# A change to a kernel

A Trainium2 kernel in Tile. Each change is traced through the code before it is run; then its result is given, and at the end why.

## The inputs

From the reference program:

~~~python
D_MODEL = 1024
BATCH = 1
SEQ = 512
DEPTH = 2
N_A_LAYERS = DEPTH // 2
N_B_LAYERS = DEPTH - N_A_LAYERS
CHUNK = 128
A_WIDTH = D_MODEL
A_GROUPS = 8
A_GROUP_DIM = A_WIDTH // A_GROUPS
HEAD_DIM = 64
N_Q_HEADS = D_MODEL // HEAD_DIM
N_KV_HEADS = 4
GQA_GROUP = N_Q_HEADS // N_KV_HEADS
WINDOW = 128
BLOCK = 128
D_FF = 2816
CONV_WIDTH = 3
PLE_DIM = 256
EPS = 1e-6
kernel_name = "yoco_gmlp_swa_sink_hybrid"
_drawn_inputs = setup_inputs
def setup_inputs(seed: int = 0) -> dict:
    key = jax.random.key(seed)
    ks = jax.random.split(key, 26)
    f32 = jnp.float32
    def nrm(k, shape, scale):
        return jax.random.normal(k, shape, f32) * scale
    def gain(k, shape):
        return 1.0 + 0.02 * jax.random.normal(k, shape, f32)
    d = D_MODEL
    return {
        "x": nrm(ks[0], (BATCH, SEQ, d), 1.0),
        "p": nrm(ks[1], (DEPTH, BATCH, SEQ, PLE_DIM), 1.0),
        "norm_mix": gain(ks[2], (DEPTH, d)),
        "norm_ffn": gain(ks[3], (DEPTH, d)),
        "norm_ple": gain(ks[4], (DEPTH, d)),
        "norm_kv": gain(ks[5], (d,)),
        "norm_final": gain(ks[6], (d,)),
        "a_w_in": nrm(ks[7], (N_A_LAYERS, d, 2 * A_WIDTH), d ** -0.5),
        "a_norm_v": gain(ks[8], (N_A_LAYERS, A_WIDTH)),
        "a_w_s": nrm(ks[9], (N_A_LAYERS, A_GROUPS, CHUNK, CHUNK), CHUNK ** -0.5),
        "a_b_s": 1.0 + nrm(ks[10], (N_A_LAYERS, A_GROUPS, CHUNK), 0.02),
        "a_w_out": nrm(ks[11], (N_A_LAYERS, A_WIDTH, d), A_WIDTH ** -0.5),
        "w_kv": nrm(ks[12], (d, 2 * N_KV_HEADS * HEAD_DIM), d ** -0.5),
        "b_w_q": nrm(ks[13], (N_B_LAYERS, d, N_Q_HEADS * HEAD_DIM), d ** -0.5),
        "b_sinks": nrm(ks[14], (N_B_LAYERS, N_Q_HEADS), 0.5),
        "b_w_o": nrm(ks[15], (N_B_LAYERS, N_Q_HEADS * HEAD_DIM, d), (N_Q_HEADS * HEAD_DIM) ** -0.5),
        "f_w_up": nrm(ks[16], (DEPTH, d, 2 * D_FF), d ** -0.5),
        "f_conv_w": nrm(ks[17], (DEPTH, CONV_WIDTH, 2 * D_FF), CONV_WIDTH ** -0.5),
        "f_conv_b": nrm(ks[18], (DEPTH, 2 * D_FF), 0.01),
        "f_w_down": nrm(ks[19], (DEPTH, D_FF, d), D_FF ** -0.5),
        "ple_w_in": nrm(ks[20], (DEPTH, PLE_DIM, d), PLE_DIM ** -0.5),
        "ple_w_gate": nrm(ks[21], (DEPTH, d, d), d ** -0.5),
        "ple_b_gate": nrm(ks[22], (DEPTH, d), 0.01),
    }
def setup_inputs(seed=0):
    import zlib
    import numpy as np
    out = dict(_drawn_inputs(seed))
    spreads = {}
    factors = {'norm_mix': 3.428,
     'norm_ffn': 3.746,
     'norm_ple': 64.0,
     'norm_kv': 8.0,
     'norm_final': 7.486,
     'a_norm_v': 7.98,
     'a_b_s': 5.419,
     'b_sinks': 22.768,
     'f_conv_b': 7.294,
     'ple_b_gate': 64.0}
    for name, (base, spread) in spreads.items():
        noise = np.random.default_rng([zlib.crc32(name.encode()), seed]).standard_normal(out[name].shape)
        drawn = base * np.exp(spread * noise) if base else spread * noise
        out[name] = __import__('jax').numpy.asarray(drawn.astype(out[name].dtype))
    for name, factor in factors.items():
        out[name] = (out[name] * factor).astype(out[name].dtype)
    return out
~~~

## The kernel

This version passes the check below. Lines that stand in the diff are not repeated here, as marked.

~~~python
from contextlib import ExitStack
import concourse.bass as bass
import concourse.tile as tile
from concourse import mybir
from concourse._compat import with_exitstack
from concourse.masks import make_identity
F32 = mybir.dt.float32
F32R = mybir.dt.float32r
AF = mybir.ActivationFunctionType
ALU = mybir.AluOpType
P = 128
D = 1024
S = 512
KD = D // P
NC = S // P
FF = 2816
NJ = FF // P
PARTS = [(0, 8), (8, 15), (15, 22)]
SLOTS = 9
HEADS = 16
HD = 64
GROUPS = 4
# ... lines 23 to 28 stand in the diff
    ("norm_mix", 2 * KD), ("norm_ffn", 2 * KD), ("norm_ple", 2 * KD), ("norm_kv", KD),
    ("norm_final", KD), ("a_norm_v", KD), ("conv_w", 2 * 3 * 2 * NJ), ("conv_b", 2 * 2 * NJ),
    ("ple_b_gate", 2 * KD),
]:
    VEC[_name] = _at
    _at += _n
# ... lines 35 to 40 stand in the diff
    const = ctx.enter_context(tc.tile_pool(name="const", bufs=1))
    hp = ctx.enter_context(tc.tile_pool(name="hp", bufs=1))
    xp = ctx.enter_context(tc.tile_pool(name="xp", bufs=1))
    ap = ctx.enter_context(tc.tile_pool(name="arena", bufs=1))
# ... lines 45 to 58 stand in the diff
    def plan_ffn(l):
        for i, (j0, j1) in enumerate(PARTS):
            if i == 0:
                plan_cols(t["w_up"][l], j1, KD)
            else:
                plan_cols(t["w_up"][l, j0 + 1 : j1], j1 - j0 - 1, KD)
# ... lines 65 to 99 stand in the diff
            src = raws[i][:, lo : lo + n]
            nc.scalar.copy(wh[:, :n], src)
            nc.vector.tensor_sub(wl[:, :n], src, wh[:, :n].bitcast(F32))
            ready[u] = (wh, wl, n)
            state["unit"] += 1
    def take():
        u = state["next"]
# ... lines 107 to 114 stand in the diff
            parts += [(wh, wl, j * cols) for j in range(n // cols)]
        assert len(parts) == kk
        return parts
    def mm3(ps, parts, xs, c0, n=P, first=True, last=True):
        for k, ((wh, wl, off), (xh, xl)) in enumerate(zip(parts, xs)):
            a, b = off + c0, off + c0 + n
            st = first and k == 0
            en = last and k == len(parts) - 1
# ... lines 123 to 170 stand in the diff
    def split(src, hi, lo):
        nc.scalar.copy(hi, src)
        nc.vector.tensor_sub(lo, src, hi.bitcast(F32))
    def xtiles(pool, pre, tags):
        res = []
        for k in range(KD):
            hi = pool.tile([P, S], F32R, tag=f"{tags}h{k}", name=f"{pre}h{k}")
            lo = pool.tile([P, S], F32R, tag=f"{tags}l{k}", name=f"{pre}l{k}")
            res.append((hi, lo))
        return res
    class Norm:
        def __init__(self, name, gains):
# ... lines 183 to 191 stand in the diff
                self.acc = sq
            else:
# ... lines 194 to 199 stand in the diff
            std = tp.tile([P, S], F32, tag="sq", name=f"{self.name}std")
            nc.scalar.activation(std, ps, AF.Sqrt, bias=eps)
            r = tp.tile([P, S], F32, tag="rstd", name=f"{self.name}rstd")
            nc.vector.reciprocal(r, std)
            return r
        def rstd_tok(self):
            ps = psum(f"{self.name}mst")
            for c in range(NC):
                nc.tensor.matmul(ps[:, c : c + 1], self.acc[:, c * P : (c + 1) * P], ones[:, 0:1],
                                 start=True, stop=True)
            std = tp.tile([P, NC], F32, tag="stdt", bufs=1, name=f"{self.name}stdt")
            nc.scalar.activation(std, ps[:, :NC], AF.Sqrt, bias=eps)
# ... lines 212 to 217 stand in the diff
        for c in range(4):
            parts = chunk(256, kk)
            for j in range(2):
                m = 2 * c + j
                ps = psum(f"d{m}")
                mm3(ps, parts, xs, j * P)
                nc.vector.tensor_add(h[m], h[m], ps)
                if norm is not None:
                    norm.take(m)
    def ffn(l, norm, nxt):
        xs = norm.xs[0][0]
        rstds = []
        def up(j):
            parts = chunk(256, KD)
            cs = []
            for s in range(2):
                ps = psum(f"up{j}_{s}")
                mm3(ps, parts, xs, s * P)
                if not rstds:
                    rstds.append(norm.rstd())
                hs = tp.tile([P, S], F32, tag="hs", name=f"hs{j}_{s}")
                nc.vector.tensor_mul(hs, ps, rstds[0])
                col = s * NJ + j
                cw = [v("conv_w", (l * 3 + i) * 2 * NJ + col) for i in range(3)]
                c = tp.tile([P, S], F32, tag=f"c{s}", name=f"c{j}_{s}")
                nc.scalar.activation(c, hs, AF.Identity, bias=v("conv_b", l * 2 * NJ + col), scale=cw[2])
                nc.vector.scalar_tensor_tensor(c[:, 1:], hs[:, : S - 1], cw[1], c[:, 1:], op0=ALU.mult, op1=ALU.add)
                nc.vector.scalar_tensor_tensor(c[:, 2:], hs[:, : S - 2], cw[0], c[:, 2:], op0=ALU.mult, op1=ALU.add)
                cs.append(c)
            a = tp.tile([P, S], F32, tag="sg", name=f"a{j}")
            nc.scalar.activation(a, cs[0], AF.Silu)
            nc.vector.tensor_mul(a, a, cs[1])
            hi = ap.tile([P, S], F32R, tag=f"ah{j % SLOTS}", name=f"ah{j}")
            lo = ap.tile([P, S], F32R, tag=f"al{j % SLOTS}", name=f"al{j}")
            split(a, hi, lo)
            return hi, lo
        act = [up(0)]
        pe = None
        for i, (j0, j1) in enumerate(PARTS):
            act += [up(j) for j in range(j0 + 1, j1)]
            last = j1 == NJ
            if last:
                pe = ple_in(l)
            nact = [] if last else [up(j1)]
            dense_add(act, j1 - j0, nxt if last else None)
            act = nact
        return pe
    def ple_in(l):
        pw = chunk(S, 2)
        px = [(a[:, o : o + S], b[:, o : o + S]) for a, b, o in pw]
        pe = []
        for c in range(2):
            parts = chunk(256, 4)
            for q in range(2):
                pq = mp.tile([P, 2, S], F32, tag=f"m{2 * c + q}", name=f"pe{c}_{q}")
                for j in range(2):
                    ps = psum(f"pin{c}_{q}_{j}")
                    mm3(ps, parts[2 * q : 2 * q + 2], px, j * P)
                    nc.scalar.copy(pq[:, j, :], ps)
                    pe.append(pq[:, j, :])
        return pe
    def ple(l, norm, nxt, pe):
        xs = norm.xs[0][0]
        rstd = None
        for c in range(4):
            parts = chunk(256, KD)
            for j in range(2):
                m = 2 * c + j
                ps = psum(f"gate{m}")
                mm3(ps, parts, xs, j * P)
                if rstd is None:
                    rstd = norm.rstd()
                z = tp.tile([P, S], F32, tag="hs", name=f"z{m}")
                nc.vector.tensor_mul(z, ps, rstd)
                sg = tp.tile([P, S], F32, tag="sg", name=f"gs{m}")
                nc.scalar.activation(sg, z, AF.Sigmoid, bias=v("ple_b_gate", l * KD + m))
                nc.vector.tensor_mul(sg, sg, pe[m])
# ... lines 295 to 316 stand in the diff
    nc.vector.reciprocal(rv, rv)
    for c in range(NC):
        nc.vector.tensor_scalar_mul(zv[c], zv[c], rv[:, c : c + 1])
    us = []
    for c in range(4):
        parts = chunk(256, KD)
        for j in range(2):
            m = 2 * c + j
            ps = psum(f"u{m}")
            mm3(ps, parts, xs, j * P)
            z = tp.tile([P, S], F32, tag="hs", name=f"uz{m}")
            nc.vector.tensor_mul(z, ps, rstd)
            u = tp.tile([P, S], F32, tag="sg", name=f"u{m}")
            nc.scalar.activation(u, z, AF.Gelu_apprx_tanh)
            sp = psum(f"s{m}")
            for b in range(NC):
                nc.tensor.matmul(sp[:, b * P : (b + 1) * P], zv[b][:, m * P : (m + 1) * P], wsT[:, m, :],
                                 start=True, stop=True)
            s = tp.tile([P, S], F32, tag="c0", name=f"s{m}")
            nc.vector.scalar_tensor_tensor(
                s.rearrange("p (b t) -> p b t", b=NC), sp.rearrange("p (b t) -> p b t", b=NC), v("a_norm_v", m),
                bS[:, m : m + 1, :].to_broadcast([P, NC, P]), op0=ALU.mult, op1=ALU.add)
            nc.vector.tensor_mul(u, u, s)
            hi = ap.tile([P, S], F32R, tag=f"ah{m}", name=f"ush{m}")
            lo = ap.tile([P, S], F32R, tag=f"al{m}", name=f"usl{m}")
            split(u, hi, lo)
            us.append((hi, lo))
    nf = Norm("nf0", [(xp, "x", gain("norm_ffn", 0))])
    dense_add(us, KD, nf)
    npl = Norm("np0", [(xp, "x", gain("norm_ple", 0))])
    pe = ffn(0, nf, npl)
# ... lines 348 to 457 stand in the diff
    def rows(w):
        return w.reshape(w.shape[0] // P, P, w.shape[1]).transpose(1, 0, 2)
    def cols(w, n=256):
        r = rows(w)
        return r.reshape(P, r.shape[1], -1, n).transpose(2, 0, 1, 3).reshape(w.shape[1] // n, P, -1)
    def per_feature(x):
        return x.reshape(-1, P).T
    o = {}
    o["xT"] = a["x"][0].T.reshape(KD, P, S)
    o["pT"] = np.stack([rows(a["p"][l, 0].T) for l in range(2)])
    o["vec"] = np.concatenate(
        [per_feature(a[n]) for n in ("norm_mix", "norm_ffn", "norm_ple", "norm_kv", "norm_final", "a_norm_v",
                                     "f_conv_w", "f_conv_b", "ple_b_gate")], axis=1)
    o["wsT"] = a["a_w_s"][0].transpose(2, 0, 1)
    o["b_s"] = a["a_b_s"][0].reshape(-1)
    o["sinks"] = a["b_sinks"][0]
    o["w_u"] = cols(a["a_w_in"][0][:, :D])
    o["w_v"] = cols(a["a_w_in"][0][:, D:])
    o["w_out"] = cols(a["a_w_out"][0])
    up = []
    for l in range(2):
        w = a["f_w_up"][l]
        g, u = (rows(x).reshape(P, KD, NJ, P) for x in (w[:, :FF], w[:, FF:]))
        up.append(np.stack([g, u], axis=3).transpose(2, 0, 1, 3, 4).reshape(NJ, P, -1))
    o["w_up"] = np.stack(up)
    o["w_down"] = np.stack([cols(a["f_w_down"][l]) for l in range(2)])
    o["w_pin"] = np.stack([cols(a["ple_w_in"][l]).reshape(2, 2, P, -1).transpose(0, 2, 1, 3).reshape(2, P, -1)
                           for l in range(2)])
    o["w_gate"] = np.stack([cols(a["ple_w_gate"][l]) for l in range(2)])
    o["w_kv"] = cols(a["w_kv"])
    o["w_q"] = cols(a["b_w_q"][0])
    o["w_o"] = cols(a["b_w_o"][0])
    return {k: np.ascontiguousarray(x) for k, x in o.items()}
def kernel(**inputs):
    import numpy as np
    import concourse.bacc as bacc
    from concourse.bass_utils import run_bass_kernel_spmd
    nc = bacc.Bacc("TRN2", target_bir_lowering=False, num_devices=1)
    arrays, args = {}, {}
    for name, a in _layout(inputs).items():
        arrays[f"in_{name}"] = a
        args[name] = nc.dram_tensor(f"in_{name}", a.shape, mybir.dt.from_np(a.dtype), kind="ExternalInput").ap()
    out = nc.dram_tensor("out_0", (KD, P, S), F32, kind="ExternalOutput").ap()
    with tile.TileContext(nc) as tc:
        tile_yoco(tc, args, out)
    r = run_bass_kernel_spmd(nc, [arrays], core_ids=[0])
    y = np.asarray(r.results[0]["out_0"])
    return np.ascontiguousarray(y.reshape(D, S).T).reshape(1, S, D)
~~~

## The check

Each version is built for the chip and then run in the instruction-level simulator with its race detector on. The run must end, and the outputs must be finite and agree with the reference within bounds. A version can fail by a data race, a semaphore race, a deadlock, NaN or inf, wrong values, a read of memory that it has not written, or a refusal by the build. The simulator fills memory that was never written with NaN and refuses most reads of bytes that still belong to an earlier tile. Tile gives a tile its slot at its first write; tiles of one tag take their slots in the order in which the code first writes them, while other ready work may be reordered; a deadlock over slots is found when the kernel is built.

## Change 1, to the kernel above

~~~diff
--- before.py
+++ after.py
@@ -23,6 +23,7 @@
 GQ = HEADS // GROUPS
 EPS = 1e-6
 FAR = 1e37
+FILL = {2: (1, 0), 3: (1, 1), 5: (2, 0), 7: (2, 1), 9: (3, 0), 11: (3, 1)}
 VEC = {}
 _at = 0
 for _name, _n in [
@@ -35,6 +36,7 @@
 NVEC = _at
 UNIT = 1024
 WBUFS = 4
+FIRST = [(0, 2), (2, 4), (4, 8)]
 @with_exitstack
 def tile_yoco(ctx: ExitStack, tc: tile.TileContext, t, out: bass.AP):
     nc = tc.nc
@@ -45,14 +47,18 @@
     wp = ctx.enter_context(tc.tile_pool(name="wp", bufs=1))
     mp = ctx.enter_context(tc.tile_pool(name="mp", bufs=1))
     tp = ctx.enter_context(tc.tile_pool(name="tp", bufs=2))
-    mmp = ctx.enter_context(tc.tile_pool(name="mmp", bufs=4, space=bass.MemoryType.PSUM))
-    scp = ctx.enter_context(tc.tile_pool(name="scp", bufs=1, space=bass.MemoryType.PSUM))
+    mmp = ctx.enter_context(tc.tile_pool(name="mmp", bufs=8, space=bass.MemoryType.PSUM))
     def psum(name):
         return mmp.tile([P, S], F32, tag="mm", name=name)
     pieces = []
-    def plan(ap_, n, cols, keep=False):
-        m = n if n <= UNIT else (n // cols + 1) // 2 * cols
-        pieces.append((ap_, n, [(0, m), (m, n - m)] if m < n else [(0, n)], keep))
+    def plan(ap_, n, cols, own=None):
+        if own and len(own) > 1:
+            m = n // len(own)
+            cuts = [(q * m, m) for q in range(len(own))]
+        else:
+            m = n if n <= UNIT else (n // cols + 1) // 2 * cols
+            cuts = [(0, m), (m, n - m)] if m < n else [(0, n)]
+        pieces.append((ap_, n, cuts, own))
     def plan_cols(w, n_chunks, kk, cols=256, k0=0):
         for c in range(n_chunks):
             plan(w[c, :, k0 * cols : (k0 + kk) * cols], kk * cols, cols)
@@ -65,35 +71,49 @@
             if i + 1 < len(PARTS):
                 plan_cols(t["w_up"][l, j1 : j1 + 1], 1, KD)
             else:
-                plan(t["pT"][l], 2 * S, S, keep=True)
+                plan(t["pT"][l], 2 * S, S, own=[(mp, "m4", "m5")])
                 plan_cols(t["w_pin"][l], 2, 4)
             plan_cols(t["w_down"][l], 4, j1 - j0, k0=j0)
-    plan_cols(t["w_v"], 4, KD)
+    for k0, k1 in FIRST:
+        plan(t["w_v"][0, :, k0 * 256 : k1 * 256], (k1 - k0) * 256, 256)
+    plan_cols(t["w_v"][1:], 3, KD)
     plan_cols(t["w_u"], 4, KD)
     plan_cols(t["w_out"], 4, KD)
     plan_ffn(0)
     plan_cols(t["w_gate"][0], 4, KD)
-    plan_cols(t["w_kv"], 2, KD)
-    plan_cols(t["w_q"], 4, KD)
+    plan_cols(t["w_kv"][0:1], 1, KD)
+    plan_cols(t["w_q"][0:1], 1, KD)
+    plan_cols(t["w_kv"][1:2], 1, KD)
+    plan_cols(t["w_q"][1:4], 3, KD)
     plan_cols(t["w_o"], 4, KD)
     plan_ffn(1)
-    plan_cols(t["w_gate"][1], 4, KD)
-    units = [(i, lo, n) for i, (_, _, cuts, _) in enumerate(pieces) for lo, n in cuts]
+    plan_cols(t["w_gate"][1], 2, KD)
+    free = [j % SLOTS for j in range(NJ, NJ + 8)]
+    for c in range(2):
+        plan(t["w_gate"][1, 2 + c], 2 * UNIT, 256,
+             own=[(ap, f"ah{q}", f"al{q}") for q in free[4 * c : 4 * c + 4]])
+    units = [(i, q, lo, n) for i, p in enumerate(pieces) for q, (lo, n) in enumerate(p[2])]
     raws, ready = {}, {}
-    state = {"raw": 0, "unit": 0, "next": 0}
+    state = {"raw": 0, "unit": 0, "next": 0, "tags": [0, 1, 2], "turn": 0, "pt": 0}
+    def load(upto):
+        while state["raw"] < min(upto, len(pieces)):
+            j = state["raw"]
+            a, m = pieces[j][:2]
+            tags = state["tags"]
+            r = wp.tile([P, 2 * UNIT], F32, tag=f"r{tags[state['turn'] % len(tags)]}", bufs=1, name=f"wraw{j}")
+            state["turn"] += 1
+            nc.sync.dma_start(r[:, :m], a)
+            raws[j] = r
+            state["raw"] += 1
     def pump(upto):
         while state["unit"] < min(upto, len(units)):
-            i, lo, n = units[state["unit"]]
-            while state["raw"] <= i:
-                j = state["raw"]
-                a, m = pieces[j][:2]
-                r = wp.tile([P, 2 * UNIT], F32, tag="wraw", bufs=3, name=f"wraw{j}")
-                nc.sync.dma_start(r[:, :m], a)
-                raws[j] = r
-                state["raw"] += 1
+            i, q, lo, n = units[state["unit"]]
+            load(i + 1)
             u = state["unit"]
-            if pieces[i][3]:
-                wh, wl = (mp.tile([P, UNIT], F32R, tag=f"m{s}", name=f"keep{u}_{s}") for s in (4, 5))
+            own = pieces[i][3]
+            if own:
+                pool, *tags = own[q]
+                wh, wl = (pool.tile([P, n], F32R, tag=tg, name=f"own{u}_{tg}") for tg in tags)
             else:
                 wh = wp.tile([P, UNIT], F32R, tag="wh", bufs=WBUFS, name=f"wh{u}")
                 wl = wp.tile([P, UNIT], F32R, tag="wl", bufs=WBUFS, name=f"wl{u}")
@@ -107,8 +127,8 @@
         pump(u + 1)
         state["next"] += 1
         return ready.pop(u)
-    def chunk(cols, kk):
-        pump(state["next"] + WBUFS)
+    def chunk(cols, kk, ahead=WBUFS):
+        pump(state["next"] + ahead)
         parts = []
         while len(parts) < kk:
             wh, wl, n = take()
@@ -123,48 +143,29 @@
             nc.tensor.matmul(ps, wh[:, a:b], xh, start=st, stop=False)
             nc.tensor.matmul(ps, wh[:, a:b], xl, start=False, stop=False)
             nc.tensor.matmul(ps, wl[:, a:b], xh, start=False, stop=en)
-    def mm3t(ps, xs, parts, c0, n, tok):
-        last = len(parts) - 1
+    def mm3t(ps, xs, parts, c0, n, tok, first=True, last=True):
         for k, ((wh, wl, off), (xh, xl)) in enumerate(zip(parts, xs)):
             a, b = off + c0, off + c0 + n
             s = slice(tok * P, (tok + 1) * P)
-            nc.tensor.matmul(ps, xh[:, s], wh[:, a:b], start=k == 0, stop=False)
+            st = first and k == 0
+            en = last and k == len(parts) - 1
+            nc.tensor.matmul(ps, xh[:, s], wh[:, a:b], start=st, stop=False)
             nc.tensor.matmul(ps, xl[:, s], wh[:, a:b], start=False, stop=False)
-            nc.tensor.matmul(ps, xh[:, s], wl[:, a:b], start=False, stop=k == last)
+            nc.tensor.matmul(ps, xh[:, s], wl[:, a:b], start=False, stop=en)
     vec = const.tile([P, NVEC], F32, name="vec")
-    nc.scalar.dma_start(vec, t["vec"])
+    nc.sync.dma_start(vec, t["vec"])
     def v(name, i):
         c = VEC[name] + i
         return vec[:, c : c + 1]
-    h = []
-    for k in range(KD):
-        hk = hp.tile([P, S], F32, tag=f"h{k}", name=f"h{k}")
-        nc.sync.dma_start(hk, t["xT"][k])
-        h.append(hk)
-    pump(2)
+    h = [hp.tile([P, S], F32, tag=f"h{k}", name=f"h{k}") for k in range(KD)]
+    for i, (k0, k1) in enumerate(FIRST):
+        load(i + 1)
+        for k in range(k0, k1):
+            nc.sync.dma_start(h[k], t["xT"][k])
     ones = const.tile([P, P], F32, name="ones")
     nc.vector.memset(ones, 1.0 / D)
     eps = const.tile([P, 1], F32, name="eps")
     nc.vector.memset(eps, EPS)
-    ident = const.tile([P, P], F32, name="ident")
-    make_identity(nc, ident)
-    dist = const.tile([P, 2 * P], F32, name="dist")
-    nc.gpsimd.iota(dist, pattern=[[-1, 2 * P]], base=P, channel_multiplier=1,
-                   allow_small_or_imprecise_dtypes=True)
-    nc.gpsimd.affine_select(out=dist, in_=dist, pattern=[[-1, 2 * P]], compare_op=ALU.is_ge,
-                            fill=FAR, base=P, channel_multiplier=1)
-    nc.gpsimd.affine_select(out=dist, in_=dist, pattern=[[1, 2 * P]], compare_op=ALU.is_ge,
-                            fill=FAR, base=-1, channel_multiplier=-1)
-    wsT = mp.tile([P, 8, P], F32, tag="m4", name="wsT")
-    nc.scalar.dma_start(wsT, t["wsT"])
-    bS = mp.tile([P, 8, P], F32, tag="m5", name="bS")
-    nc.scalar.dma_start(bS.rearrange("p a b -> p (a b)"), t["b_s"].partition_broadcast(P))
-    sink = const.tile([P, HEADS], F32, name="sink")
-    nc.scalar.dma_start(sink, t["sinks"].partition_broadcast(P))
-    sink8 = const.tile([P, HEADS], F32, name="sink8")
-    nc.vector.tensor_scalar_mul(sink8, sink, 8.0)
-    nc.gpsimd.affine_select(out=wsT, in_=wsT, pattern=[[0, 8], [1, P]], compare_op=ALU.is_ge,
-                            fill=0.0, base=0, channel_multiplier=-1)
     def split_scaled(src, g, hi, lo):
         nc.scalar.activation(hi, src, AF.Copy, scale=g)
         nc.vector.scalar_tensor_tensor(lo, src, g, hi.bitcast(F32), op0=ALU.mult, op1=ALU.subtract)
@@ -183,9 +184,10 @@
             self.name = name
             self.xs = [(xtiles(pool, f"{name}{i}", tags), g) for i, (pool, tags, g) in enumerate(gains)]
             self.acc = None
-        def take(self, k):
-            for xs, g in self.xs:
-                split_scaled(h[k], g(k), *xs[k])
+        def split(self, k, i):
+            xs, g = self.xs[i]
+            split_scaled(h[k], g(k), *xs[k])
+        def square(self, k):
             sq = tp.tile([P, S], F32, tag="sq", name=f"{self.name}sq{k}")
             nc.scalar.activation(sq, h[k], AF.Square)
             if self.acc is None:
@@ -194,6 +196,9 @@
                 acc = tp.tile([P, S], F32, tag="acc", name=f"{self.name}acc{k}")
                 nc.gpsimd.tensor_add(acc, self.acc, sq)
                 self.acc = acc
+        def take(self, k):
+            self.split(k, 0)
+            self.square(k)
         def rstd(self):
             ps = psum(f"{self.name}ms")
             nc.tensor.matmul(ps, ones, self.acc, start=True, stop=True)
@@ -212,6 +217,8 @@
             r = tp.tile([P, NC], F32, tag="rstdt", bufs=1, name=f"{self.name}rstdt")
             nc.vector.reciprocal(r, std)
             return r
+    def slope(hd):
+        return 2.0 ** (-8.0 * (hd + 1) / HEADS)
     def gain(name, l=0):
         return lambda k: v(name, l * KD + k)
     def dense_add(xs, kk, norm, take_next=True):
@@ -295,22 +302,56 @@
                 nc.vector.tensor_add(h[m], h[m], sg)
                 nxt.take(m)
     n0 = Norm("n0", [(xp, "x", gain("norm_mix", 0))])
+    xs = n0.xs[0][0]
+    vps = [psum(f"v0_{c}") for c in range(NC)]
+    for k0, k1 in FIRST:
+        parts = chunk(256, k1 - k0, ahead=1)
+        for k in range(k0, k1):
+            n0.split(k, 0)
+        for k in range(k0, k1):
+            for c in range(NC):
+                mm3t(vps[c][:, :256], xs[k : k + 1], parts[k - k0 : k - k0 + 1], 0, 256, c, k == 0, k == KD - 1)
     for k in range(KD):
-        n0.take(k)
-    xs = n0.xs[0][0]
+        n0.square(k)
+    ident = const.tile([P, P], F32, name="ident")
+    make_identity(nc, ident)
+    far = const.tile([P, 2 * P], F32, name="far")
+    nc.gpsimd.iota(far, pattern=[[1, 2 * P]], base=-P, channel_multiplier=-1,
+                   allow_small_or_imprecise_dtypes=True)
+    nc.gpsimd.affine_select(out=far, in_=far, pattern=[[-1, 2 * P]], compare_op=ALU.is_ge,
+                            fill=-FAR, base=P, channel_multiplier=1)
+    nc.gpsimd.affine_select(out=far, in_=far, pattern=[[1, 2 * P]], compare_op=ALU.is_ge,
+                            fill=-FAR, base=-1, channel_multiplier=-1)
+    qscale = const.tile([P, KD], F32, name="qscale")
+    for hd in range(HEADS):
+        nc.gpsimd.memset(qscale[hd % 2 * HD : (hd % 2 + 1) * HD, hd // 2 : hd // 2 + 1], 1.0 / (8.0 * slope(hd)))
+    wsT = mp.tile([P, 8, P], F32, tag="m4", name="wsT")
+    nc.scalar.dma_start(wsT, t["wsT"])
+    bS = mp.tile([P, 8, P], F32, tag="m5", name="bS")
+    nc.scalar.dma_start(bS.rearrange("p a b -> p (a b)"), t["b_s"].partition_broadcast(P))
+    sink = const.tile([P, HEADS], F32, name="sink")
+    nc.scalar.dma_start(sink, t["sinks"].partition_broadcast(P))
+    nc.gpsimd.affine_select(out=wsT, in_=wsT, pattern=[[0, 8], [1, P]], compare_op=ALU.is_ge,
+                            fill=0.0, base=0, channel_multiplier=-1)
     rt = n0.rstd_tok()
-    rstd = n0.rstd()
     zv = [mp.tile([P, D], F32, tag=f"m{c}", name=f"zv{c}") for c in range(NC)]
     ssv = const.tile([P, NC, 4], F32, name="ssv")
+    rstd = None
     for q in range(4):
-        parts = chunk(256, KD)
+        if q:
+            parts = chunk(256, KD)
         for c in range(NC):
-            ps = psum(f"v{q}_{c}")
-            mm3t(ps[:, :256], xs, parts, 0, 256, c)
+            if q:
+                ps = psum(f"v{q}_{c}")
+                mm3t(ps[:, :256], xs, parts, 0, 256, c)
+            else:
+                ps = vps[c]
             z = zv[c][:, q * 256 : (q + 1) * 256]
             nc.scalar.activation(z, ps[:, :256], AF.Gelu_apprx_tanh, scale=rt[:, c : c + 1])
             sq = tp.tile([P, S], F32, tag="sq", name=f"vsq{q}_{c}")
             nc.scalar.activation(sq[:, :256], z, AF.Square, accum_out=ssv[:, c, q : q + 1])
+        if q == 0:
+            rstd = n0.rstd()
     rv = const.tile([P, NC], F32, name="rv")
     nc.vector.tensor_reduce(rv, ssv, axis=mybir.AxisListType.X, op=ALU.add)
     nc.scalar.activation(rv, rv, AF.Sqrt, bias=eps, scale=1.0 / D)
@@ -348,110 +389,215 @@
     nm = Norm("n1", [(ap, "a", gain("norm_kv")), (xp, "x", gain("norm_mix", 1))])
     ple(0, npl, nm, pe)
     xkv, xq = nm.xs[0][0], nm.xs[1][0]
-    rt = nm.rstd_tok()
-    rstd = nm.rstd()
-    kds = [mp.tile([P, 2, S], F32, tag=f"m{j}", name=f"kd{j}") for j in range(2)]
-    kd = [kds[g // 2][:, g % 2, :] for g in range(GROUPS)]
+    at = ctx.enter_context(tc.tile_pool(name="at", bufs=1))
+    kh = [mp.tile([P, 2, S], F32R, tag=f"m{j}", name=f"kh{j}") for j in range(2)]
+    kl = [mp.tile([P, 2, S], F32R, tag=f"m{2 + j}", name=f"kl{j}") for j in range(2)]
+    sides = [slice(0, HD), slice(HD, P)]
     parts = chunk(256, KD)
+    kps = []
     for j in range(2):
         ps = psum(f"k{j}")
         mm3(ps, parts, xkv, j * P)
+        kps.append(ps)
+        for k in range(4 * j, 4 * j + 4):
+            nm.split(k, 1)
+    rt = nm.rstd_tok()
+    rstd = nm.rstd()
+    def queries(parts, g, j):
+        ps = psum(f"q{g}_{j}")
+        mm3(ps, parts, xq, j * P)
+        qf = tp.tile([P, S], F32, tag="sq", name=f"qf{g}_{j}")
+        m = 2 * g + j
+        nc.vector.scalar_tensor_tensor(qf, ps, qscale[:, m : m + 1], rstd, op0=ALU.mult, op1=ALU.mult)
+        qs = []
         for e in range(2):
-            lo = slice(e * HD, (e + 1) * HD)
-            for f in range(2):
-                nc.vector.tensor_mul(kd[2 * j + e][f * HD : (f + 1) * HD, :], ps[lo, :], rstd[lo, :])
+            q = tp.tile([P, S], F32R, tag=("hs", "sg", "c0", "c1")[2 * j + e], name=f"q{g}_{j}_{e}")
+            me, it = sides[e], sides[1 - e]
+            nc.scalar.copy(q[me, :], qf[me, :])
+            nc.vector.tensor_sub(q[it, :], qf[me, :], q[me, :].bitcast(F32))
+            qs.append(q)
+        return qs
     parts = chunk(256, KD)
-    vt = mp.tile([P, NC, 256], F32, tag="m2", name="vt")
-    for c in range(NC):
+    state["tags"] = [0, 1]
+    qs = {0: queries(parts, 0, 0)}
+    for j in range(2):
+        kf = tp.tile([P, S], F32, tag="acc", name=f"kf{j}")
+        nc.vector.tensor_mul(kf, kps[j], rstd)
+        for e in range(2):
+            me = sides[e]
+            for side in (me, sides[1 - e]):
+                nc.scalar.copy(kh[j][side, e, :], kf[me, :])
+            for side in sides:
+                nc.vector.tensor_sub(kl[j][side, e, :], kf[me, :], kh[j][me, e, :].bitcast(F32))
+    qs[0] += queries(parts, 0, 1)
+    vt = wp.tile([P, 2, NC, 256], F32R, tag="r2", bufs=1, name="vt")
+    def values(parts, c):
         ps = psum(f"vv{c}")
         mm3t(ps[:, :256], xkv, parts, 0, 256, c)
-        nc.scalar.activation(vt[:, c, :], ps[:, :256], AF.Copy, scale=rt[:, c : c + 1])
-    oh = [ap.tile([P, S], F32R, tag=f"ah{m}", name=f"oh{m}") for m in range(KD)]
-    ol = [ap.tile([P, S], F32R, tag=f"al{m}", name=f"ol{m}") for m in range(KD)]
-    def attend(g, n, qs):
+        nc.scalar.activation(vt[:, 0, c, :], ps[:, :256], AF.Copy, scale=rt[:, c : c + 1])
+        nc.vector.scalar_tensor_tensor(vt[:, 1, c, :], ps[:, :256], rt[:, c : c + 1], vt[:, 0, c, :].bitcast(F32),
+                                       op0=ALU.mult, op1=ALU.subtract)
+    o2 = [[ap.tile([P, S], F32R, tag=f"a{x}{m}", name=f"o{x}{m}") for x in "hl"] for m in range(KD)]
+    steps = [(g, n) for g in range(GROUPS) for n in range(NC)]
+    live = {}
+    def scores(i):
+        g, n = steps[i]
         k0 = 0 if n else P
         nk = 2 * P - k0
         t0 = (n - 1) * P + k0
-        sc = scp.tile([P, GQ, 2 * P], F32, tag="sc", name=f"sc{g}_{n}")
-        pr = mp.tile([P, GQ, 2 * P], F32, tag=f"m{3 + n % 2}", name=f"pr{g}_{n}")
+        pr = mp.tile([P, GQ, 2 * P], F32, tag=f"m{4 + i % 2}", name=f"pr{i}")
+        mx = at.tile([P, GQ], F32, tag="mx", bufs=2, name=f"mx{i}")
         for e in range(GQ):
-            lo = slice((e % 2) * HD, (e % 2 + 1) * HD)
-            nc.tensor.matmul(sc[:, e, :nk], qs[e // 2][lo, n * P : (n + 1) * P], kd[g][lo, t0 : t0 + nk],
-                             start=True, stop=True)
-            slope = 2.0 ** (-8.0 * (GQ * g + e + 1) / HEADS)
-            nc.vector.scalar_tensor_tensor(pr[:, e, :nk], dist[:, k0:], -8.0 * slope, sc[:, e, :nk],
-                                           op0=ALU.mult, op1=ALU.add)
-        mx = tp.tile([P, GQ], F32, tag="mx", name=f"mx{g}_{n}")
-        nc.vector.tensor_reduce(mx, pr[:, :, :nk], axis=mybir.AxisListType.X, op=ALU.max)
-        hs = slice(GQ * g, GQ * (g + 1))
-        nc.vector.tensor_max(mx, mx, sink8[:, hs])
-        nm_ = tp.tile([P, GQ], F32, tag="nm", name=f"nm{g}_{n}")
-        nc.vector.tensor_scalar_mul(nm_, mx, -0.125)
-        sm = tp.tile([P, GQ], F32, tag="sm", name=f"sm{g}_{n}")
+            if e % 2 == 0:
+                sc = psum(f"sc{i}_{e}")
+            o = sc[:, (e % 2) * 256 : (e % 2) * 256 + nk]
+            q = qs[g][e][:, n * P : (n + 1) * P]
+            nc.tensor.matmul(o, q, kh[g // 2][:, g % 2, t0 : t0 + nk], start=True, stop=False)
+            nc.tensor.matmul(o, q, kl[g // 2][:, g % 2, t0 : t0 + nk], start=False, stop=True)
+            hd = GQ * g + e
+            nc.vector.tensor_tensor_reduce(out=pr[:, e, :nk], in0=far[:, k0:], in1=o, scale=slope(hd),
+                                           scalar=sink[:, hd : hd + 1], op0=ALU.add, op1=ALU.max,
+                                           accum_out=mx[:, e : e + 1])
+        neg = at.tile([P, GQ], F32, tag="neg", bufs=2, name=f"neg{i}")
+        nc.vector.tensor_scalar_mul(neg, mx, -1.0)
+        sm = at.tile([P, GQ], F32, tag="sm", bufs=2, name=f"sm{i}")
         for e in range(GQ):
-            nc.scalar.activation(pr[:, e, :nk], pr[:, e, :nk], AF.Exp, bias=nm_[:, e : e + 1], scale=0.125,
+            nc.scalar.activation(pr[:, e, :nk], pr[:, e, :nk], AF.Exp, bias=neg[:, e : e + 1],
                                  accum_out=sm[:, e : e + 1])
-        ds = tp.tile([P, GQ], F32, tag="ds", name=f"ds{g}_{n}")
-        nc.vector.tensor_add(ds, sink[:, hs], nm_)
+        ds = at.tile([P, GQ], F32, tag="ds", bufs=2, name=f"ds{i}")
+        nc.vector.tensor_add(ds, sink[:, GQ * g : GQ * (g + 1)], neg)
         nc.scalar.activation(ds, ds, AF.Exp)
+        live[i] = (pr, nk, sm, ds)
+    def weights(i):
+        pr, nk, sm, ds = live[i]
         nc.vector.tensor_add(ds, ds, sm)
         nc.vector.reciprocal(ds, ds)
+        dg = tp.tile([P, GQ, P], F32, tag="acc", name=f"dg{i}")
         for e in range(GQ):
-            nc.vector.tensor_scalar_mul(pr[:, e, :nk], pr[:, e, :nk], ds[:, e : e + 1])
-        return pr, nk
-    def mix(g, n, pr, nk):
-        nb = nk // P
-        tr = scp.tile([P, 2, S], F32, tag="tr", name=f"tr{g}_{n}")
-        for b in range(nb):
+            nc.gpsimd.tensor_scalar_mul(dg[:, e, :], ident, ds[:, e : e + 1])
+        live[i] = (pr, nk, dg)
+    def turn(i):
+        pr, nk, dg = live[i]
+        pts = []
+        for b in range(nk // P):
+            tr = psum(f"tr{i}_{b}")
             for e in range(GQ):
-                nc.tensor.transpose(tr[:, b, e * P : (e + 1) * P], pr[:, e, b * P : (b + 1) * P], ident)
-        pt = mp.tile([P, 2, S], F32, tag="m5", name=f"pt{g}_{n}")
-        nc.scalar.copy(pt[:, 0, :], tr[:, 0, :])
-        if nb == 2:
-            nc.vector.tensor_copy(pt[:, 1, :], tr[:, 1, :])
-        ps = psum(f"pv{g}_{n}")
-        for b in range(nb):
-            c = n - nb + 1 + b
-            nc.tensor.matmul(ps[:HD, :], vt[:, c, g * HD : (g + 1) * HD], pt[:, b, :], start=b == 0, stop=b == nb - 1)
+                nc.tensor.matmul(tr[:, e * P : (e + 1) * P], pr[:, e, b * P : (b + 1) * P], dg[:, e, :],
+                                 start=True, stop=True)
+            q = state["pt"] = (state["pt"] + 1) % 3
+            pool, tag = (ap, f"{SLOTS - 1}") if q == 2 else (at, f"{q}")
+            ph = pool.tile([P, S], F32R, tag=f"ah{tag}", name=f"ph{i}_{b}")
+            pl = pool.tile([P, S], F32R, tag=f"al{tag}", name=f"pl{i}_{b}")
+            split(tr, ph, pl)
+            pts.append((ph, pl))
+        live[i] = pts
+    def mix(i):
+        g, n = steps[i]
+        pts = live.pop(i)
+        ps = psum(f"pv{i}")
+        for b, (ph, pl) in enumerate(pts):
+            c = n - len(pts) + 1 + b
+            vh, vl = (vt[:, x, c, g * HD : (g + 1) * HD] for x in range(2))
+            end = b == len(pts) - 1
+            nc.tensor.matmul(ps[:HD, :], vh, ph, start=b == 0, stop=False)
+            nc.tensor.matmul(ps[:HD, :], vh, pl, start=False, stop=False)
+            nc.tensor.matmul(ps[:HD, :], vl, ph, start=False, stop=end)
         cols = slice(n * P, (n + 1) * P)
         for e in range(GQ):
-            m, lo = 2 * g + e // 2, slice((e % 2) * HD, (e % 2 + 1) * HD)
+            oh, ol = o2[2 * g + e // 2]
             src = ps[:HD, e * P : (e + 1) * P]
-            nc.scalar.copy(oh[m][lo, cols], src)
-            nc.vector.tensor_sub(ol[m][lo, cols], src, oh[m][lo, cols].bitcast(F32))
-    def queries(parts, g, j):
-        ps = psum(f"q{g}_{j}")
-        mm3(ps, parts, xq, j * P)
-        q = tp.tile([P, S], F32, tag=f"c{j}", name=f"q{g}_{j}")
-        nc.vector.tensor_mul(q, ps, rstd)
-        return q
-    pend = []
-    parts = chunk(256, KD)
-    qs = [queries(parts, 0, j) for j in range(2)]
-    for g in range(GROUPS):
-        nq = []
-        for n in range(NC):
-            a = attend(g, n, qs)
-            if g + 1 < GROUPS and n % 2 == 0:
-                if n == 0:
-                    parts = chunk(256, KD)
-                nq.append(queries(parts, g + 1, n // 2))
-            if pend:
-                mix(*pend.pop())
-            pend.append((g, n, *a))
-        qs = nq
-    mix(*pend.pop())
+            nc.scalar.copy(oh[sides[e % 2], cols], src)
+            nc.vector.tensor_sub(ol[sides[e % 2], cols], src, oh[sides[e % 2], cols].bitcast(F32))
+    box = {}
+    def fill(i):
+        if i < 2:
+            if i == 0:
+                box["v"] = chunk(256, KD)
+            for c in (2 * i, 2 * i + 1):
+                values(box["v"], c)
+        elif i in FILL:
+            g, j = FILL[i]
+            if j == 0:
+                box["q"] = chunk(256, KD)
+                qs[g] = []
+            qs[g] += queries(box["q"], g, j)
+        elif 14 <= i <= 16:
+            m = i - 14
+            if m % 2 == 0:
+                box[m // 2] = chunk(256, KD)
+            ps = psum(f"o{m}")
+            mm3(ps, box[m // 2][:6], o2[:6], m % 2 * P, last=False)
+            box[f"o{m}"] = ps
+    last = len(steps)
+    for i in range(last + 2):
+        if i < last:
+            scores(i)
+        fill(i)
+        if 0 <= i - 2:
+            mix(i - 2)
+        if 0 <= i - 1 < last:
+            turn(i - 1)
+        if i < last:
+            weights(i)
+    state["tags"] = [0, 1, 2]
     nf = Norm("nf1", [(xp, "x", gain("norm_ffn", 1))])
-    dense_add(list(zip(oh, ol)), KD, nf)
+    for c in range(4):
+        parts = box[c] if c in box else chunk(256, KD)
+        for m in (2 * c, 2 * c + 1):
+            ps = box.get(f"o{m}")
+            if ps is None:
+                ps = psum(f"o{m}")
+                mm3(ps, parts, o2, m % 2 * P)
+            else:
+                mm3(ps, parts[6:], o2[6:], m % 2 * P, first=False)
+            nc.vector.tensor_add(h[m], h[m], ps)
+            nf.take(m)
     npl = Norm("np1", [(xp, "x", gain("norm_ple", 1))])
     pe = ffn(1, nf, npl)
-    fin = Norm("fin", [])
-    ple(1, npl, fin, pe)
-    rstd = fin.rstd()
-    for k in range(KD):
-        y = tp.tile([P, S], F32, tag="hs", name=f"y{k}")
-        nc.vector.scalar_tensor_tensor(y, h[k], v("norm_final", k), rstd, op0=ALU.mult, op1=ALU.mult)
-        (nc.sync if k % 2 else nc.scalar).dma_start(out[k], y)
+    xs = npl.xs[0][0]
+    parts, rstd = [], None
+    N = S // 2
+    for hf in range(2):
+        cols = slice(hf * N, (hf + 1) * N)
+        xc = [(a[:, cols], b[:, cols]) for a, b in xs]
+        ms, acc = None, None
+        for m in range(KD):
+            if hf == 0 and m % 2 == 0:
+                parts.append(chunk(256, KD))
+            ps = psum(f"gate{hf}_{m}")[:, :N]
+            mm3(ps, parts[m // 2], xc, m % 2 * P)
+            if rstd is None:
+                rstd = npl.rstd()
+            z = tp.tile([P, N], F32, tag="hs", name=f"z{hf}_{m}")
+            nc.vector.tensor_mul(z, ps, rstd[:, cols])
+            sg = tp.tile([P, N], F32, tag="sg", name=f"gs{hf}_{m}")
+            nc.scalar.activation(sg, z, AF.Sigmoid, bias=v("ple_b_gate", KD + m))
+            nc.vector.tensor_mul(sg, sg, pe[m][:, cols])
+            nc.vector.tensor_add(h[m][:, cols], h[m][:, cols], sg)
+            sq = tp.tile([P, N], F32, tag="sq", name=f"fsq{hf}_{m}")
+            nc.scalar.activation(sq, h[m][:, cols], AF.Square)
+            if m == 0 or m == KD - 1:
+                nacc = sq
+            else:
+                nacc = tp.tile([P, N], F32, tag="acc", name=f"facc{hf}_{m}")
+                nc.gpsimd.tensor_add(nacc, acc, sq)
+            if m == KD - 1:
+                ms = psum(f"fms{hf}")[:, :N]
+                nc.tensor.matmul(ms, ones, acc, start=True, stop=False)
+                nc.tensor.matmul(ms, ones, nacc, start=False, stop=True)
+            acc = nacc
+        std = tp.tile([P, N], F32, tag="c0", name=f"fstd{hf}")
+        nc.scalar.activation(std, ms, AF.Sqrt, bias=eps)
+        fr = tp.tile([P, N], F32, tag="c1", name=f"frstd{hf}")
+        nc.vector.reciprocal(fr, std)
+        for c in range(4):
+            y = wp.tile([P, 2, N], F32, tag="r0" if c % 2 else "r1", bufs=1, name=f"y{hf}_{c}")
+            for j in range(2):
+                m = 2 * c + j
+                nc.vector.scalar_tensor_tensor(y[:, j, :], h[m][:, cols], v("norm_final", m), fr,
+                                               op0=ALU.mult, op1=ALU.mult)
+            (nc.sync if c % 2 else nc.scalar).dma_start(
+                out[2 * c : 2 * c + 2, :, cols].rearrange("k p s -> p k s"), y)
 def _layout(inputs):
     import numpy as np
     a = {k: np.asarray(x) for k, x in inputs.items()}
~~~

### Trace

1. Hunks in order.
 - `FILL`, `FIRST`: schedule tables.
 - Pools: `mmp` bufs 4 to 8, `scp` removed. `plan` takes `own`, a list of private destination tags.
 - Plan order: `w_v[0]` in three pieces, kv and q interleaved, the last two gate chunks own arena tags.
 - `load`/`pump`: raws rotate over tags r0 to r2, each bufs=1. `chunk` gains `ahead`; `mm3t` gains `first`/`last`.
 - Start: `h` loads interleaved with raws; constants moved later; `far`, `qscale` new.
 - `Norm.take` split into `split` and `square`.
 - Attention rewritten: `kh`/`kl` (m0 to m3), `q` (hs, sg, c0, c1), `vt` (r2), `pr` (m4/m5), `dg` (acc), `ph`/`pl` (`at` and ah8/al8).
 - Output projection partly hoisted; last gate and final norm done in column halves; `y` in r0/r1.

2. Does everything fit? PSUM: 8 tiles of [128,512] fp32, 2 KiB each, are exactly 8 banks, and no other PSUM pool remains.
 SBUF bytes per partition: hp 16384, xp 32768, arena 9·2·2048 = 36864, wp 3·8192 + 8·4096 = 57344, mp 6·4096 = 24576. tp has seven tags of two 2048 slots, 28672, plus about 64. `at` is 8192 plus about 256 for the small statistics. const: `vec` 440 columns = 1760, ones 512, ident 512, far 1024, others about 224, giving 4032.
 Total about 209152. The Trainium skill's SBUF page gives about 208 KiB = 212992 usable. About 3.8 KB remains, so it fits, narrowly.

3. First projection. `plan` for `FIRST` makes pieces of 512, 512 and 1024 columns, one unit each. `chunk(256, k1 - k0, ahead=1)` collects 2, 2 and 4 parts, so `assert len(parts) == kk` holds. Four `vps` banks stay open; `mm3t` starts at k=0 and stops at k=7. Each group has its own bank, so the PSUM page's warning about two open groups in one bank does not apply. `n0.square` runs before `rstd_tok`. `rstd()` is called after q=0, and no later `acc` tile is needed before it. `vec` is loaded before the first `split`. Closed.

4. Does the chunk order match the plan? Calls: K (kv0), q0, values at i=0 (kv1), q1 at i=2, q2 at i=5, q3 at i=9, o0 at 14, o1 at 16, o2 and o3 afterwards. The plan is kv0, q0, kv1, q1 to q3, o0 to o3. They match.

5. Query and key packing. `q[me]` holds the high part of head e, `q[it]` its low part. `kh` holds K high on both sides and `kl` K low on both sides. The two matmuls over 128 rows give (qh+ql)·kh + (qh+ql)·kl, a full product. Head index: m=2g+j, side e is head 4g+2j+e; `qscale` column hd//2, side hd%2 agrees, and `qs[g][e]` is appended in that order. The vector subtractions read both SBUF inputs from `me`, so they start in one quadrant as the Vector page asks.

6. Scores. `q` carries 1/(8·slope). `far` is −distance, −1e37 where masked. `(far + o)·slope` = qk/8 − slope·distance, equal to the old score times 0.125. `accum_out` with `op1=ALU.max` from the `sink` initial value yields the maximum including the sink. Operands: `far` in SBUF, one PSUM input, a [P,1] sink: legal by the one-PSUM-input rule. That scale multiplies the sum, and that a pointer `scalar` seeds the reduction, is not printed; the Trainium skill does not say. The algebra fits only that reading, which the writer plainly relied on.
 For n=0, nk=128 and t0=0; for n=3, t0=256 and nk=256. Two heads use columns 0 to 255 and 256 to 511 of a bank; the second `start=True` follows the first group's stop, and clears bits, not data.

7. Softmax and transposition. `neg` = −max, Exp with the accumulator, `ds` = exp(sink − max) + sum, inverted. `dg` is the diagonal of `ds`; the matmul yields pr[t,s]·ds[t] transposed. GpSimd reads only SBUF (`ident`, `ds`). Masked values are about −1e37·slope, finite, and exponentiate to 0. Closed.

8. Slots in the attention loop. Query tags have two slots: group 2 at i=5 needs group 0 gone, last read by `scores(3)`; group 3 at i=9 needs group 1, last read at i=7. `pr` alternates; `turn(i)` at i+1 precedes `scores(i+2)`. `dg(i)` is consumed at i+1. Each `turn` creates at most two `ph`, and `mix(i-2)` precedes `turn(i-1)`, so three buffers suffice. `mix` uses c = n−1, n (or 0), which matches the key blocks. `vt` in r2: its tags are cut to `[0, 1]` after kv1's raw was loaded and its conversions issued, and r2 is reused only after the loop, behind the last `mix`.
 `o2` takes ah0 to ah7 at i=2, after `values` at i=0 and 1 last reads `xkv`.

9. Can the hoisted projection deadlock? At i=14 the units of o0 and o1 fill the four wh slots. At i=16 the pump also plans o2: its first unit takes the slot of o0's first unit (k 0 to 3, last used by `o1` at i=15). Its second unit needs o0's second unit (k 4 to 7), held until `mm3(ps, parts[6:], o2[6:], ...)` after the loop. That matmul needs `mix(12)` to `mix(15)`, which need no later wh tile. Other ready work may go ahead of the blocked copy. PSUM: `o0` to `o2` hold three banks, and the remaining five rotate through short-lived tiles. No cycle results.
 Accumulation: `last=False` over o2[:6], complete by `mix(11)` at i=13, then `first=False` with the final stop. Each box has its own bank.

10. Last gate. `free` = [4,5,6,7,8,0,1,2]; two pieces of 2048 each become four cuts of 512. They are first pumped at the second gate chunk, after all `dense_add` reads of act 15 to 21 are written in code. Gate chunks 0 and 1 occupy the four wh slots, and nothing later asks for one, so retaining `parts` for both halves blocks nothing.
 In the final norm, `acc` sums m=0 to 6 and the second matmul adds m=7. `y` in r0/r1 follows the last raw conversions; its DMA pairs [p,k,s] with [p,k,s], and each half waits for the earlier output by the slot.

11. Other moved reads. `nm.split(k, 1)` runs for all eight k before `queries`, and `h` is unchanged meanwhile. `kps` holds two banks until `kf`. pT own tiles take m4/m5 after `wsT`/`bS`, and after `pr` in layer 1. K and V high parts are written as F32R by ScalarE copies or activations, low parts by VectorE.

12. No fault follows. The riskiest new access is the o2 weight unit waiting on a retained o0 unit, closed by `mm3(ps, parts[6:], o2[6:], ...)` needing no later slot. Residual doubts are the semantics of `tensor_tensor_reduce` and the narrow space. The forecast is a pass.

Verdict before the run: it passes the check (chance of passing: 82 in 100).

### Result

The version passed the check.

## Why change 1 passed

A near version read memory that it had not written, or went out of bounds:

~~~text
RuntimeError: Attempt to read data for sbuf tensor oh4_4575 (id: 710) accessed memory that's potentially conflicting with
  - n10h4_4008 (line 178, id: 598)
~~~

From that version to this one:

~~~diff
--- before.py
+++ after.py
@@ -522,6 +522,6 @@
                 qs[g] = []
             qs[g] += queries(box["q"], g, j)
-        elif i in (13, 14, 15):
-            m = i - 13
+        elif 14 <= i <= 16:
+            m = i - 14
             if m % 2 == 0:
                 box[m // 2] = chunk(256, KD)
@@ -533,5 +533,5 @@
         if i < last:
             scores(i)
-            fill(i)
+        fill(i)
         if 0 <= i - 2:
             mix(i - 2)
~~~

The hoisted projection was the easiest place to break. `mm3(ps, box[m // 2][:6], o2[:6], m % 2 * P, last=False)` needs all four 128-column blocks of `o2[4]` and `o2[5]`. The last block, columns 384 to 511, is written by `mix(11)` (g=2, n=3), which runs at i=13 after `fill(13)`. `elif 14 <= i <= 16` places the first such read at i=14, behind that write in code order, so Tile orders it.

The near version used `elif i in (13, 14, 15)`. Its `fill(13)` preceded `mix(11)`, and a read ahead of its writer in the code gets no wait. `mix(8)` to `mix(10)` had already written `oh4` up to column 383; the rest of tag `ah4` still held `n10h4`, the tile of `Norm("n1", ...)` on the arena. The message names this pair: `oh4_4575` against `n10h4_4008`.

The second hunk goes with the shift: with `fill(i)` outside `if i < last`, i=16 still computes m=2, where `last` is 16. The deciding rule, that a dependency follows code order and a slot keeps old bytes until rewritten, comes from the code and the message.

On a chip. No chip run of this version is shown, and a pass in the simulator leaves that open.

The trace in hindsight. The forecast was right. Step 9 decided it: "complete by `mix(11)` at i=13" is the order the near version lacked, although step 12 ranked the weight slots as the greater risk.

Step 8 is false in "`o2` takes ah0 to ah7 at i=2": a slot is taken at first write, so `mix(0)` at i=2 takes only tags 0 and 1; tags 2 and 3 follow at i=6, 4 and 5 at i=10, 6 and 7 at i=14. `xkv` is still last read at i=1, so the conclusion stands.

Step 6 rested on a guess about `tensor_tensor_reduce`; the pass supports that reading in the simulator only. That the tiles fit and that no slot deadlock arises is settled for the build; the figure of 209152 bytes itself is not printed by it.

To carry over. When a partial accumulation is hoisted into a software-pipelined loop, find the iteration and the position within it of the last write to every column it reads, and check that the read comes later in the code.
